# A change to a kernel

A Trainium2 kernel in raw Bass. Each change is traced through the code before it is run; then its result is given, and at the end why.

## The inputs

From the reference program:

~~~python
D_MODEL = 1024
BATCH = 1
SEQ = 512
DEPTH = 2
MEM_LEN = 256
D_FF = 2816
CONV_CH = 256
CONV_W = 31
SC_CH = 256
SC_W = 3
N_HEADS = 8
HEAD_DIM = 64
ATT_W = N_HEADS * HEAD_DIM
IDX_HEADS = 4
IDX_DIM = 64
TOPK_MAX = 256
Q_BLOCK = 128
ROPE_THETA = 10000.0
XA_HEADS = 4
XA_DIM = D_MODEL // XA_HEADS
MIX_W = CONV_CH + SC_CH + ATT_W
SPLIT_SIZES = (CONV_CH, CONV_CH,
               SC_CH, SC_CH, SC_CH,
               ATT_W, ATT_W, ATT_W,
               IDX_HEADS * IDX_DIM, IDX_DIM, IDX_HEADS)
N_IN = sum(SPLIT_SIZES)
SPLIT_POINTS = tuple(int(v) for v in np.cumsum(SPLIT_SIZES)[:-1])
IDX_SCALE = (IDX_HEADS ** -0.5) * (IDX_DIM ** -0.5)
RET_HEADS = 4
RET_QK_DIM = 64
RET_V_DIM = 128
RET_CHUNK = 128
DIFF_HEADS = 4
DIFF_HEAD_DIM = 64
DIFF_V_DIM = 2 * DIFF_HEAD_DIM
FFN_HIDDEN = ((int(math.ceil(8 * D_MODEL / 3)) + 255) // 256) * 256
NORM_EPS = 1e-6
RET_Q_W = RET_HEADS * RET_QK_DIM
RET_V_W = RET_HEADS * RET_V_DIM
DIFF_V_W = DIFF_HEADS * DIFF_V_DIM
def setup_inputs(seed=0):
    out = dict(first_inputs(seed))
    for name, value in second_inputs(seed + 1).items():
        if name != "x":
            out[name + "_2"] = value
    return out
def setup_inputs(seed=0):
    import zlib
    import numpy as np
    out = dict(_drawn_inputs(seed))
    spreads = {}
    factors = {'ffn1_norm': 3.291,
     'conf_ln_g': 4.903,
     'conf_ln_b': 4.841,
     'xa_norm': 8.0,
     'mem_norm': 8.0,
     'ffn2_norm': 5.337,
     'final_norm': 3.314,
     'ret_norm_2': 17.005,
     'diff_norm_2': 12.894,
     'ffn_norm_2': 2.979,
     'final_norm_2': 8.119}
    for name, (base, spread) in spreads.items():
        noise = np.random.default_rng([zlib.crc32(name.encode()), seed]).standard_normal(out[name].shape)
        drawn = base * np.exp(spread * noise) if base else spread * noise
        out[name] = __import__('jax').numpy.asarray(drawn.astype(out[name].dtype))
    for name, factor in factors.items():
        out[name] = (out[name] * factor).astype(out[name].dtype)
    return out
~~~

## The kernel

This version passes the check below. Parts that the changes do not touch are left out, as marked.

~~~python
import math
from contextlib import ExitStack, contextmanager
import numpy as np
import concourse.bass as bass
from concourse import mybir
F32 = mybir.dt.float32
F32R = mybir.dt.float32r
I32 = mybir.dt.int32
ACT = mybir.ActivationFunctionType
ALU = mybir.AluOpType
AX_X = mybir.AxisListType.X
P = 128
S = 512
D = 1024
F = 2816
KT = D // P
# ... lines 17 to 19 left out
CH = KT * P
# ... lines 21 to 24 left out
TAPS, SC_TAPS = 31, 3
# ... lines 26 to 28 left out
MADE, ADDED = 2 * TAPS, 2 * TAPS - 2
# ... lines 30 to 34 left out
C_ID, C_ONE, C_ROT, C_DIST, C_NEG, C_DEC, C_BIG, C_INV = 0, 128, 256, 384, 896, 1408, 1920, 2048
# ... lines 36 to 57 left out
N_FFN = 2 * F_TILES + KT * len(F_GROUPS)
# ... lines 59 to 108 left out
class Chain:
    def __init__(self, sem):
        self.sem, self.base, self.k = sem, 0, 0
    def done(self, eng, ins):
        ins.then_inc(self.sem, 1)
        self.k += 1
        eng.wait_ge(self.sem, self.base + self.k)
# ... lines 116 to 123 left out
def two_blocks(nc, A, out):
    ctx = ExitStack()
    with ctx:
        def sb(name, shape, dt=F32):
            return ctx.enter_context(nc.sbuf_tensor(name, shape, dt))
        def sem(name):
            return ctx.enter_context(nc.semaphore(name))
        x = sb("x", [P, KT * S])
# ... lines 132 to 137 left out
        small = sb("small", [P, 128])
        mem = sb("mem", [P, 16140])
        with ExitStack() as operands:
            u_hi, u_lo, h_hi, h_lo = (
                operands.enter_context(nc.sbuf_tensor(n, [P, KT * S], F32R)) for n in ("u_hi", "u_lo", "h_hi", "h_lo"))
        spare = sb("spare", [P, 4 * KT * S])
        U_HI, U_LO, H_HI = 0, KT, 2 * KT
        bank = [ctx.enter_context(nc.psum_tensor(f"bank{i}", [P, S], F32)) for i in range(8)]
# ... lines 146 to 153 left out
        def view(at, n):
            return mem[:, at:at + n]
        def tile(t, k, n=1):
            if isinstance(k, int):
                return t[:, k * S:(k + n) * S]
            return t[:, bass.ds(k * S, n * S)]
        def col(k):
            return par[:, k:k + 1] if isinstance(k, int) else par[:, bass.ds(k, 1)]
        def f32(ap):
            return ap.bitcast(F32)
        ident, rot = const[:, C_ID:C_ID + P], const[:, C_ROT:C_ROT + P]
        ones = const[:, C_ONE:C_ONE + P]
        one = const[:, C_ONE:C_ONE + 1]
        y_buf = [view(13572, S), view(14084, S)]
        square, diag = y_buf
        rope_t = view(14596, S)
        sumsq = rope_t
        conv = [view(15108, S), view(15620, S)]
        gate_t, tanh_t, up_t = view(0, S), view(S, S), view(2 * S, S)
# ... lines 173 to 178 stand in the diff
        q_t, k_t, v_t = view(0, 2048), view(2048, 2048), view(4096, 2048)
        work = [view(6144 + WTILES[t], P * (t + 1)) for t in range(NQ)]
        pt = [[view(7424 + 1664 * i, 2048) for i in range(2)],
              [spare[:, U_LO * S + 1664 * i:U_LO * S + 1664 * i + 2048] for i in range(2)]]
        q_idx = [view(7424 + S * h, S) for h in range(2)]
        a_pad = [view(9472 + (PAD + S) * i, PAD + S) for i in range(2)]
        k_idx = view(10556, S)
        tap_t = [tile(spare, H_HI + 6 + i) for i in (0, 1, KT, KT + 1)]
        rot_c, rot_s, rstd_2 = (tile(spare, H_HI + i) for i in (4, 5, KT + 4))
        relu_t = [view(8448 + S * i, S) for i in range(2)]
        c_pad = [view(11520 + (SC_PAD + S) * i, SC_PAD + S) for i in range(2)]
        b_gate = [view(12548 + S * i, S) for i in range(2)]
        yb_t = [view(10752, S), b_gate[0]]
        sc_t = tap_t[0]
        qx = view(0, 4096)
        km, vm = view(4096, 2048), view(6144, 2048)
        mem_in = view(8192, 2048)
        ptx = [view(10240 + 1024 * i, 1024) for i in range(2)]
        dq_t, dk_t, dv_t = view(0, 1024), view(1024, 1024), view(2048, 2048)
        rq_t, rk_t, rv_t = view(4096, 1024), view(5120, 1024), view(6144, 2048)
        d_pt = [view(8192 + P * (t * (t + 1) // 2), P * (t + 1)) for t in range(NQ)]
        d_s = [[view(9472 + P * (t * (t + 1) + j * (t + 1)), P * (t + 1)) for j in range(2)] for t in range(NQ)]
        bias_t = view(12032, S)
        decay_t = [view(12544 + S * i, S) for i in range(2)]
        sd = [[view(13572 + 1280 * e + S * j - P * (j * (j - 1) // 2), S - j * P) for j in range(NQ)] for e in range(2)]
        tanh_g = [view(S * i, S) for i in range(2)]
        gate_s = [tile(spare, H_HI + h) for h in range(4)]
        z_t = [tile(spare, 3 * KT + h) for h in range(4)]
        d_z, r_z = cos_t, [sin_t, z_t[3]]
        x_in = view(0, 4096)
        par_in = view(8192, G_N)
        pos_i = view(9216, S).bitcast(I32)
        ang, turns, cos_half, x_sq = view(9728, S), view(10752, S), view(11264, S), view(11776, NQ * D)
        lam_in = view(10240, 2 * 4 * 64)
        y_out = tile(spare, U_HI, KT)
        z_in = view(2048, 4096)
        j_sq, j_sum = view(2048, 4096), view(6144, S)
        j_diag, j_scale = y_buf[0], conv[1]
        neg_max = [small[:, i:i + 1] for i in range(8)]
        row_sum = [small[:, 8 + i:9 + i] for i in range(8)]
        row_inv = [small[:, 16 + i:17 + i] for i in range(8)]
        var, inv = small[:, 24:28], small[:, 28:32]
        ln_var, ln_inv = small[:, 32:36], small[:, 36:40]
        w_idx = small[:, 40:56]
        max8 = small[:, 56:64]
        d_var, r_var = small[:, 64:80], small[:, 80:96]
        minus_half = small[:, 96:112]
        neg_lam = small[:, 112:114]
        lam_s = small[:, 114:118]
        half_pi = small[:, 118:119]
        mem_var, mem_inv = small[:, 120:122], small[:, 122:124]
# ... lines 230 to 234 left out
        S_BANK, T_BANK = (4, 5, 3), (6, 7)
        raw_in = [sem(f"raw_in{i}") for i in range(RING)]
        setup_in, x_landed, mem_landed, stored = sem("setup_in"), [sem(f"x_landed{t}") for t in range(NQ)], sem("mem_landed"), sem("stored")
        j_squared, j_diag_set, j_bc, j_set, z_rounded = (sem(n) for n in ("j_squared", "j_diag_set", "j_bc", "j_set", "z_rounded"))
        y_scaled = [sem(f"y_scaled{t}") for t in range(NQ)]
        first_in, par_in_set, x_squared = sem("first_in"), sem("par_in_set"), sem("x_squared")
        rounded = sem("rounded")
        split = sem("split")
        tiles = sem("tiles")
        taken = sem("taken")
        u_rounded, u_ready = sem("u_rounded"), sem("u_ready")
        sq_sum = sem("sq_sum")
        stat_mm, stat_var, stat_inv, stat_diag, stat_bc, rstd_set = (
            sem(n) for n in ("stat_mm", "stat_var", "stat_inv", "stat_diag", "stat_bc", "rstd_set"))
        x_set, x_tr = sem("x_set"), sem("x_tr")
        par_tr, par_set, tab_set, pool_set = sem("par_tr"), sem("par_set"), sem("tab_set"), sem("pool_set")
        tab_sin = sem("tab_sin")
        f_tanh, f_prod, f_rounded, f_ready = sem("f_tanh"), sem("f_prod"), sem("f_rounded"), sem("f_ready")
        rot_mm, roped = sem("rot_mm"), sem("roped")
        k_low = sem("k_low")
        wi_tr, wi_set = sem("wi_tr"), sem("wi_set")
        idx_mm, idx_relu, idx_add = sem("idx_mm"), sem("idx_relu"), sem("idx_add")
        pads, a_tanh, a_glu = sem("pads"), sem("a_tanh"), sem("a_glu")
        tap_made, tap_added = sem("tap_made"), sem("tap_added")
        y_made, y_rounded, y_ready = sem("y_made"), sem("y_rounded"), sem("y_ready")
        v_mm, v_set = sem("v_mm"), sem("v_set")
        ln_mean, ln_cent, ln_sq, ln_mm, ln_v, ln_i, ln_d, ln_bc, ln_y, ln_z, ln_t = (
            sem(n) for n in ("ln_mean", "ln_cent", "ln_sq", "ln_mm", "ln_v", "ln_i", "ln_d", "ln_bc", "ln_y", "ln_z", "ln_t"))
# ... lines 263 to 268 stand in the diff
        r_mm, r_dec, dec_set, rpv_mm, g_tanh, al_set = (
            sem(n) for n in ("r_mm", "r_dec", "dec_set", "rpv_mm", "g_tanh", "al_set"))
        d_squared, d_var_set, d_inv_set, d_scaled, d_tr = (
            sem(n) for n in ("d_squared", "d_var_set", "d_inv_set", "d_scaled", "d_tr"))
        r_squared, r_var_set, r_inv_set, r_scaled, r_tr, r_out, r_gated, r_rounded, r_ready = (
            sem(n) for n in ("r_squared", "r_var_set", "r_inv_set", "r_scaled", "r_tr", "r_out", "r_gated", "r_rounded", "r_ready"))
        chain_v, chain_a, chain_p = sem("chain_v"), sem("chain_a"), sem("chain_p")
        W = {n: A[n].rearrange("l (k p) n -> l p k n", p=P) for n in (
            "ffn1_w_gate", "ffn1_w_up", "ffn1_w_down", "w_in", "w_out", "xa_wq", "xa_wkv", "xa_wo",
            "ffn2_w_gate", "ffn2_w_up", "ffn2_w_down", "w_in_2", "w_out_2", "w_gate_2", "w_up_2", "w_down_2")}
        block = ctx.enter_context(nc.Block())
        @block.sync
        def _(sp_e):
            def load(p, w, l, k0, kn, c, width=P):
                sp_e.wait_ge(split, p.no + 1)
                dst = raw[:, p.slot, 0:kn * P].rearrange("p (k n) -> p k n", n=P)[:, :, 0:width]
                cols = slice(c, c + width) if isinstance(c, int) else bass.ds(c, width)
                sp_e.dma_start(dst, w[l, :, k0:k0 + kn, cols]).then_inc(raw_in[p.slot], 16)
            def load_ffn(n, l, gate, up, down, ahead=0):
                for f0, fn in F_GROUPS:
                    with sp_e.Fori(0 if f0 else ahead, fn // 2) as i:
                        for j in range(4):
                            load(At(n + j, i), W[up if j % 2 else gate], l, 0, KT, (i * 2 + (f0 + j // 2)) * P)
# ... lines 292 to 296 left out
            def load_plain(n, l, name, chunks, first=0, values=False):
                with sp_e.Fori(0, chunks // 4) as i:
                    for j in range(4):
                        load(At(n + j, i), W[name], l, 0, KT, (i * 4 + (first + (swapped(n + j, j) if values else j))) * P)
            sp_e.dma_start(const[:, 0:2 * P], A["consts"][:, 0:2 * P]).then_inc(first_in, 16)
            sp_e.dma_start(par_in[0:2 * KT, 0:P], A["ffn1_norm"].rearrange("l (i c) -> (l i) c", c=P)).then_inc(first_in, 16)
            for t in range(NQ):
                sp_e.dma_start(x_in[:, t * D:(t + 1) * D], A["x"][0, t * P:(t + 1) * P, :]).then_inc(x_landed[t], 16)
            for j in range(4):
                load(At(j), W["ffn1_w_up" if j % 2 else "ffn1_w_gate"], 0, 0, KT, j // 2 * P)
# ... lines 307 to 325 left out
            for l in range(2):
                n = L1_AT[l]
                load_ffn(n, l, "ffn1_w_gate", "ffn1_w_up", "ffn1_w_down", ahead=1 - l)
                for c in range(N_IN1):
                    first, width = IN1[c if c < C_V else C_V + swapped(n + O_MIX + c, c - C_V)]
                    load(At(n + O_MIX + c), W["w_in"], l, 0, KT, first, width)
# ... lines 332 to 343 left out
            for l in range(2):
                n = L2_AT[l]
                for c in range(24):
                    load(At(n + c), W["w_in_2"], l, 0, KT, IN2[c] * P)
# ... lines 348 to 354 left out
        def _(pe):
            mm = nc.tensor.matmul
            def chunk(p, rhs_hi, rhs_lo, kn=KT, last=None, n=S, ks=None, order=None, to=None, after=None):
# ... lines 358 to 366 left out
                for k in ks:
# ... lines 368 to 372 left out
                    mm(o, w_hi[:, s, w], rhs_hi[:, r], start=k == order[0], stop=False)
                    mm(o, w_hi[:, s, w], rhs_lo[:, r], start=False, stop=False)
                    ins = mm(o, w_lo[:, s, w], rhs_hi[:, r], start=False, stop=k == order[-1])
                if ks[-1] == order[-1]:
                    ins.then_inc(tiles, 1)
            def stat(q):
                pe.wait_ge(sq_sum, 8 * q)
                for t in range(NQ):
                    ins = mm(bank[7][:, t:t + 1], sumsq[:, t * P:(t + 1) * P], one, start=True, stop=True)
                if q == 8:
                    for t in range(NQ):
                        ins = mm(bank[7][:, NQ + t:NQ + t + 1], j_sum[:, t * P:(t + 1) * P], one, start=True, stop=True)
                ins.then_inc(stat_mm, 1)
            def spread(q):
                pe.wait_ge(stat_diag, q + 1)
                mm(bank[7][:, :], ones, diag, start=True, stop=True).then_inc(stat_bc, 1)
# ... lines 389 to 397 left out
            def result_transpose(k):
# ... lines 399 to 401 left out
                for t in range(NQ):
                    ins = nc.tensor.transpose(bank[4 + k % 2][:, t * P:(t + 1) * P], z_in[:, k * S + t * P:k * S + (t + 1) * P], ident)
                ins.then_inc(x_tr, 1)
            def ffn(n, q, f, end=False):
                for g, (f0, fn) in enumerate(F_GROUPS):
                    if g == 0:
                        if not q:
                            for k in range(KT):
                                pe.wait_ge(u_ready, k + 1)
                                chunk(At(n), u_hi, u_lo, ks=range(k, k + 1))
                        for j in range(0 if q else 1, 4):
                            first_two(At(n + j), q, j)
                            if not q and j == 1:
                                pe.wait_ge(par_in_set, 16 * 15)
                                for t in range(3):
                                    ins = nc.tensor.transpose(bank[6][:, t * P:(t + 1) * P], par_in[:, t * P:(t + 1) * P], ident)
# ... lines 418 to 425 left out
                    if end and g == len(F_GROUPS) - 1:
                        for k in range(KT):
# ... lines 428 to 446 left out
            def rotate(r0, r, n, src, rows=P):
# ... lines 448 to 450 left out
                mm(bank[R_BANK[r % 2]][0:rows, :], rot[0:rows, 0:rows], src[0:rows, :], start=True, stop=True).then_inc(rot_mm, 1)
            def transposes(e, src, blocks, to, width=P):
                for j in range(blocks):
                    ins = nc.tensor.transpose(bank[to][:, j * P:(j + 1) * P], src[:, j * P:(j + 1) * P], ident)
                ins.then_inc(e, 1)
            def values(p, hi, lo, blocks, outs, last, n=S, after=None):
# ... lines 457 to 462 left out
                for t, o in zip(blocks, outs):
                    for k in range(KT):
                        u = slice(k * n + t * P, k * n + (t + 1) * P)
                        mm(o, hi[:, u], two_slots(w_hi, p, k), start=k == 0, stop=False)
                        mm(o, hi[:, u], two_slots(w_lo, p, k), start=False, stop=False)
                        ins = mm(o, lo[:, u], two_slots(w_hi, p, k), start=False, stop=k == KT - 1)
# ... lines 469 to 476 left out
            nc.tensor.transpose(bank[3][:, 0:2 * KT], par_in[0:2 * KT, 0:P], const[0:2 * KT, C_ID:C_ID + 2 * KT]).then_inc(par_tr, 1)
            for t in range(NQ):
                pe.wait_ge(x_landed[t], 16)
            for k in range(KT):
                if k >= 4:
                    pe.wait_ge(x_set, k - 3)
                for t in range(NQ):
                    ins = nc.tensor.transpose(bank[4 + k % 4][:, t * P:(t + 1) * P],
                                              x_in[:, t * D + k * P:t * D + (k + 1) * P], ident)
                ins.then_inc(x_tr, 1)
            for l in range(2):
# ... lines 488 to 491 left out
                for c in range(C_V2):
# ... lines 493 to 512 left out
                    if 3 <= p < 6:
                        for i in range(4 * p - 12, 4 * p - 8):
# ... lines 515 to 518 left out
                            mm(bank[I_BANK[i % 4]][:, 0:P * (t + 1)], q_idx[h // 2][rows, t * P:(t + 1) * P],
                               k_idx[rows, 0:P * (t + 1)], start=True, stop=True).then_inc(idx_mm, 1)
                s0, t0 = SCORES1 * l, TRANS1 * l
                pe.wait_ge(roped, r0 + ROPES)
                pe.wait_ge(taken, n0 + C_V2 + RING)
                def pv_pair(c):
                    pe.wait_ge(t_set, t0 + 8 * c + 8)
# ... lines 526 to 529 left out
                    for j in range(NQ):
                        for e in range(2):
                            at = j * S + 64 * (2 * c + e)
                            ins = mm(turned[2][64 * e:64 * e + 64, j * P:S], v_t[:, at:at + 64],
                                     pt[c % 2][e][:, j * S:j * 3 * P + S], start=j == 0, stop=j == NQ - 1)
                    ins.then_inc(pv_mm, 1)
                for i in range(16 + LAG + 2):
                    if i < 16:
                        c, t = i // 4, i % 4
                        if i >= 2:
                            pe.wait_ge(s_min, s0 + i - 1)
                        for e in range(2):
                            rows = slice(64 * e, 64 * e + 64)
                            ins = mm(turned[D_BANK[i % 2][e]][:, 0:P * (t + 1)], q_t[rows, c * S + t * P:c * S + (t + 1) * P],
                                     k_t[rows, c * S:c * S + P * (t + 1)], start=True, stop=True)
                        ins.then_inc(s_mm, 1)
                    if i == 1:
                        for c in (C_V2, C_V2 + 1):
# ... lines 548 to 558 stand in the diff
                        pe.wait_ge(taken, n0 + N_IN1 + RING)
                        pe.wait_ge(tap_added, ADDED * (l + 1))
                        mm(turned[3][:, :], ones, conv[0], start=True, stop=False)
                        mm(turned[3][:, :], ones, conv[1], start=False, stop=True).then_inc(ln_mean, 1)
                    if i == 9:
                        pe.wait_ge(ln_sq, 2 * l + 2)
                        for t in range(NQ):
                            for c in range(2):
                                ins = mm(turned[3][:, t:t + 1], y_buf[c][:, t * P:(t + 1) * P], one, start=c == 0, stop=c == 1)
                        ins.then_inc(ln_mm, 1)
                    if i == 12:
                        pe.wait_ge(ln_d, l + 1)
                        mm(turned[3][:, :], ones, rope_t, start=True, stop=True).then_inc(ln_bc, 1)
                pe.wait_ge(y_ready, 4 * l + 4)
                plain(L + O_OUT, 8, h_hi, h_lo, last=(o_ready, PV1 * l + 4))
                q = 4 * l + 2
                for c in range(8):
# ... lines 576 to 579 left out
                    if 2 <= c < 6:
# ... lines 581 to 584 left out
                        for k in range(2):
                            for t in range(2):
                                ins = nc.tensor.transpose(bank[S_BANK[r % 2]][:, (2 * k + t) * P:(2 * k + t + 1) * P],
                                                          mem_in[:, t * D + (2 * r + k) * P:t * D + (2 * r + k + 1) * P], ident)
# ... lines 589 to 595 left out
                s0, t0 = SCORES1 * l + 16, TRANS1 * l + 32
                pe.wait_ge(taken, n0 + 8 + RING)
                pe.wait_ge(v_set, 10 * l + 10)
                for i in range(16 + LAG + 2):
                    if i < 16:
                        h, t = i // 4, i % 4
                        if i >= 3:
                            pe.wait_ge(p_exp, s0 + i - 2)
                        for c in range(2):
                            ins = mm(turned[S_BANK[i % 3]][:, 0:MEM], qx[:, (2 * h + c) * S + t * P:(2 * h + c) * S + (t + 1) * P],
# ... lines 606 to 608 left out
                    if 0 <= n < 16:
                        pe.wait_ge(p_norm, s0 + n + 1)
                        if n >= 2:
                            pe.wait_ge(t_set, t0 + n - 1)
                        transposes(t_mm, px[n % 4], 2, T_BANK[n % 2])
                    if n >= 5 and n % 4 == 1:
                        h = n // 4 - 1
                        pe.wait_ge(t_set, t0 + 4 * h + 4)
                        for d in range(2):
                            if 2 * h + d >= 3:
                                pe.wait_ge(o_ready, PV1 * l + 4 + 2 * h + d - 2)
                            for j in range(2):
                                ins = mm(turned[(2 * h + d + 1) % 3][:, :], vm[:, j * D + (2 * h + d) * P:j * D + (2 * h + d + 1) * P],
# ... lines 622 to 625 left out
            for l in range(2):
# ... lines 627 to 629 left out
                s0, t0, pv0, o0 = 2 * SCORES1 + 16 * l, 2 * TRANS1 + 16 * l, 2 * PVMM1 + 16 * l, 2 * PV1 + 4 * l
# ... lines 631 to 640 left out
                def d_scores(i):
# ... lines 642 to 644 left out
                    if i:
                        pe.wait_ge(s_min, s0 + i)
                    at = h % 2 * S
                    for j in range(2):
                        rows = slice(64 * j, 64 * j + 64)
                        ins = mm(bank[4 + j][:, 0:P * (t + 1)], dq_t[rows, at + t * P:at + (t + 1) * P],
                                 dk_t[rows, at:at + P * (t + 1)], start=True, stop=True)
                    ins.then_inc(s_mm, 1)
                def d_transposes(i):
                    pe.wait_ge(p_norm, s0 + i + 1)
                    if i:
                        pe.wait_ge(t_set, t0 + i)
# ... lines 657 to 660 left out
                    transposes(t_mm, d_s[i % 4][0], i % 4 + 1, 6)
                def d_values(i):
                    h, t = divmod(i, NQ)
                    pe.wait_ge(t_set, t0 + i + 1)
# ... lines 665 to 671 left out
                    for j in range(t + 1):
                        ins = mm(bank[7][:, t * P:(t + 1) * P], d_pt[t][:, j * P:(j + 1) * P],
                                 dv_t[:, j * S + h * P:j * S + (h + 1) * P], start=j == 0, stop=j == t)
                    ins.then_inc(pv_mm, 1)
                def d_back(h):
                    pe.wait_ge(d_scaled, 4 * l + h + 1)
                    pe.wait_ge(t_set, t0 + min(4 * h + 6, 16))
                    transposes(d_tr, d_z, NQ, 6)
                def r_scores(r):
# ... lines 681 to 687 left out
                    for x_ in range(2):
                        rows = slice(64 * x_, 64 * x_ + 64)
                        ins = mm(r_bank[x_][:, 0:S - j * P], rk_t[rows, e * S + j * P:e * S + (j + 1) * P],
                                 rq_t[rows, e * S + j * P:(e + 1) * S], start=True, stop=True)
                    ins.then_inc(r_mm, 1)
                def r_values(h):
# ... lines 694 to 697 left out
                    for t in range(NQ):
                        for j in range(t + 1):
                            ins = mm(r_bank[x_][:, t * P:(t + 1) * P], sd[x_][j][:, (t - j) * P:(t - j + 1) * P],
                                     rv_t[:, j * S + h * P:j * S + (h + 1) * P], start=j == 0, stop=j == t)
                    ins.then_inc(rpv_mm, 1)
                def r_back(h):
                    pe.wait_ge(r_scaled, 4 * l + h + 1)
                    pe.wait_ge(s_min, s0 + 16)
# ... lines 706 to 708 left out
                for c in range(24):
# ... lines 710 to 723 left out
                    if l == 0 and c == 4:
                        pe.wait_ge(j_diag_set, 1)
                        pe.wait_ge(rstd_set, q + 1)
                        mm(bank[7][:, :], ones, j_diag, start=True, stop=True).then_inc(j_bc, 1)
# ... lines 728 to 770 left out
        def _(act):
            a = nc.scalar.activation
            chain = Chain(chain_a)
            def round_weights(p, ahead=RING):
# ... lines 775 to 777 left out
                a(w_hi[:, p.slot, :], raw[:, p.slot, :], ACT.Copy).then_inc(rounded, 1)
            def finish(q, k, gain):
                a(tile(u_hi, k), tile(x, k), ACT.Copy, scale=col(gain)).then_inc(u_rounded, 1)
            def keep_rstd(q):
                act.wait_ge(stat_bc, q + 1)
                a(rstd[:, :], bank[7][:, :], ACT.Copy).then_inc(rstd_set, 1)
# ... lines 784 to 786 left out
            def ffn(n, q, f, gain, more=True, joint=False):
                for g, (f0, fn) in enumerate(F_GROUPS):
                    def pair(p, f_at, h_at):
                        step(p)
                        act.wait_ge(taken, p.no + RING + 1)
                        a(tanh_t, gate_t, ACT.Tanh, scale=0.5).then_inc(f_tanh, 1)
                        step(p.plus(1))
                        act.wait_ge(f_prod, F_TILES * f + f_at + 1)
                        a(tile(h_hi, h_at), gate_t, ACT.Copy).then_inc(f_rounded, 1)
                    if g == 0:
# ... lines 797 to 801 left out
                        a(tanh_t, gate_t, ACT.Tanh, scale=0.5).then_inc(f_tanh, 1)
                        act.wait_ge(f_prod, F_TILES * f + 1)
                        a(tile(h_hi, 0), gate_t, ACT.Copy).then_inc(f_rounded, 1)
# ... lines 805 to 810 left out
                    def down(p, k, more):
# ... lines 812 to 815 left out
                        if end and joint:
                            a(tile(j_sq, k), tile(x, k), ACT.Square, scale=col(G_FINAL + k)).then_inc(j_squared, 1)
                    if end and not more:
                        for k in range(KT):
                            step(At(n + k), k < 4)
                            act.wait_ge(taken, n + k + RING + 1)
                            a(tile(z_in, k), tile(x, k), ACT.Copy, scale=col(gain + k)).then_inc(z_rounded, 1)
# ... lines 823 to 833 left out
            def values_stored(v0, n, c, dst, scales, to=None, more=True):
# ... lines 835 to 839 left out
                for t in (2,) if c % 2 else (0, 1):
                    at = t * S + c // 2 * 2 * P
                    a(dst[:, at:at + 2 * P], block_at(p, t, to), ACT.Copy, scale=scales[:, t:t + 1]).then_inc(v_set, 1)
# ... lines 843 to 845 left out
            for k in range(KT):
                act.wait_ge(x_tr, k + 1)
                a(tile(x, k), bank[4 + k % 4][:, :], ACT.Copy).then_inc(x_set, 1)
# ... lines 849 to 859 left out
            a(sin_t[:, :], cos_t[:, :], ACT.Sin, scale=0.5)
            a(cos_half, cos_t[:, :], ACT.Sin, scale=0.5, bias=half_pi).then_inc(tab_sin, 1)
# ... lines 862 to 865 left out
            for l in range(2):
# ... lines 867 to 870 left out
                for c in range(C_V2 + 1):
# ... lines 872 to 882 left out
                            a(relu_t[i % 2][:, 0:n], bank[I_BANK[i % 4]][:, 0:n], ACT.Relu).then_inc(idx_relu, 1)
                    if c in (C_AG, C_AG + 1):
                        act.wait_ge(taken, n0 + c + RING + 1)
                        a(y_buf[c % 2], y_buf[c % 2], ACT.Tanh, scale=0.5).then_inc(a_tanh, 1)
                    for n in taps_at(c):
                        i, j = n % 2, n // 2
                        if n < 2:
                            act.wait_ge(a_glu, 4 * l + i + 1)
                        if n >= 6:
                            act.wait_ge(tap_added, ADDED * l + n - 5)
                        w, src = col(G_DW + 2 * (TAPS * l + j) + i), a_pad[i][:, j:j + S]
                        if j == 0:
                            ins = a(conv[i], src, ACT.Identity, scale=w, bias=col(G_DWB + 2 * l + i))
                        else:
                            ins = a(tap_t[n % 4], src, ACT.Copy, scale=w)
                        ins.then_inc(tap_made, 1)
                    if C_V <= c < C_V2:
# ... lines 900 to 905 stand in the diff
                        if c >= 2 and t == 0:
                            act.wait_ge(pv_mm, PVMM1 * l + c - 1)
                        for e in range(2):
                            act.wait_ge(t_mm, t0 + 2 * n + e + 1)
                            a(pt[c % 2][e][:, t * P:t * P + (t + 1) * 3 * P].rearrange("p (j n) -> p j n", n=3 * P)[:, :, 0:P],
                              bank[T_BANK[e]][:, 0:(t + 1) * P].rearrange("p (j n) -> p j n", n=P), ACT.Copy)\
                                .then_inc(t_set, 1)
                    if i < 16:
                        b, t = i % 4, i % 4
                        act.wait_ge(s_min, s0 + i + 1)
                        for e in range(2):
                            p_ = pair_of(i)[e][:, 0:P * (t + 1)]
                            ins = a(p_, p_, ACT.Exp, bias=neg_max[2 * b + e], scale=-1.0, accum_out=row_sum[2 * b + e])
                        ins.then_inc(p_exp, 1)
                    if i in (0, 1):
                        values_stored(2 * l, n0 + C_V2 + i, 2 + i, v_t, inv, more=False)
                    if i in (3, 5):
                        step(At(n0 + C_V2 + i // 4))
                    if n >= 6 and n % 4 == 2:
                        g = n // 4 - 1
                        act.wait_ge(pv_mm, PVMM1 * l + g + 1)
                        a(tile(h_hi, 4 + g), turned[2][:, :], ACT.Copy).then_inc(o_rounded, 1)
                    if i in (8, 9):
                        act.wait_ge(y_made, 2 * l + i - 7)
                        a(tile(h_hi, i - 6), yb_t[i - 8], ACT.Copy).then_inc(y_rounded, 1)
                    if i in (14, 15):
                        c = i - 14
                        act.wait_ge(ln_y, 2 * l + 2)
                        a(conv[c], conv[c], ACT.Identity, scale=col(G_LNG + 2 * l + c), bias=col(G_LNB + 2 * l + c))\
                            .then_inc(ln_z, 1)
                        act.wait_ge(ln_z, 2 * l + c + 1)
                        a(y_buf[c], conv[c], ACT.Tanh, scale=0.5).then_inc(ln_t, 1)
                    if i in (17, 18):
                        c = i - 17
                        act.wait_ge(a_glu, 4 * l + 2 + c + 1)
                        a(tile(h_hi, c), conv[c], ACT.Copy, scale=0.5).then_inc(y_rounded, 1)
                plain_finish(L + O_OUT, 4 * l + 2, G_XA + 8 * l)
                q = 4 * l + 2
                for c in range(8):
# ... lines 945 to 952 left out
                    if 3 <= c < 7:
                        r = c - 3
                        act.wait_ge(mem_tr, 4 * l + r + 1)
                        for k in range(2 * r, 2 * r + 2):
                            a(h_hi[:, k * MEM:(k + 1) * MEM], bank[S_BANK[r % 2]][:, (k % 2) * MEM:(k % 2 + 1) * MEM],
                              ACT.Copy, scale=col(G_MEM + 8 * l + k)).then_inc(gm_rounded, 1)
# ... lines 959 to 961 left out
                for g in range(4):
                    p = At(L + O_KV + 8 + 2 * g)
                    act.wait_ge(tiles, p.no + 2)
                    a(vm[:, g * MEM:(g + 1) * MEM], bank[p.slot][:, 0:MEM], ACT.Copy).then_inc(v_set, 1)
                    step(p)
                    step(p.plus(1))
                s0, t0 = SCORES1 * l + 16, TRANS1 * l + 32
                for i in range(16 + LAG + 3):
                    n = i - LAG
                    if 0 <= n < 16:
                        h, t = n // 4, n % 4
                        act.wait_ge(t_mm, t0 + n + 1)
                        if h >= 2 and t == 0:
                            act.wait_ge(pv_mm, PVMM1 * l + 4 + h - 1)
                        a(ptx[h % 2].rearrange("p (j n) -> p j n", j=2)[:, :, t * P:(t + 1) * P],
                          bank[T_BANK[n % 2]][:, 0:2 * P].rearrange("p (j n) -> p j n", n=P), ACT.Copy).then_inc(t_set, 1)
                    if i < 16:
                        act.wait_ge(s_min, s0 + i + 1)
                        if i >= 4:
                            act.wait_ge(t_mm, t0 + i - 3)
                        a(px[i % 4], turned[S_BANK[i % 3]][:, 0:MEM], ACT.Exp, bias=neg_max[i % 4], scale=-1.0,
                          accum_out=row_sum[i % 4]).then_inc(p_exp, 1)
                    if n >= 3 and (n - 3) % 4 == 3:
                        h = (n - 3) // 4
                        act.wait_ge(pv_mm, PVMM1 * l + 4 + h + 1)
                        for d in range(2):
                            a(tile(h_hi, 2 * h + d), turned[(2 * h + d + 1) % 3][:, :], ACT.Copy).then_inc(o_rounded, 1)
                plain_finish(L + O_WO, 4 * l + 3, G_FFN2 + 8 * l)
                ffn(L + O_FFN2, 4 * l + 3, 2 * l + 1, G_JOINT if l else G_FFN1 + 8, joint=l == 1)
            for l in range(2):
# ... lines 992 to 994 left out
                s0, t0, pv0, o0 = 2 * SCORES1 + 16 * l, 2 * TRANS1 + 16 * l, 2 * PVMM1 + 16 * l, 2 * PV1 + 4 * l
                token_scale = inv if l else j_inv
                def decays(e):
                    if e:
                        act.wait_ge(r_dec, 8 * l + 4)
                    for x_ in range(2):
                        a(decay_t[x_], const[:, C_DEC:C_DEC + S], ACT.Exp, scale=LOG_GAMMA[2 * e + x_]).then_inc(dec_set, 1)
# ... lines 1002 to 1005 left out
                def scale_tokens(dst, src, by, e):
                    for t in range(NQ):
                        ins = a(dst[:, t * P:(t + 1) * P], src[:, t * P:(t + 1) * P], ACT.Copy, scale=by[:, t:t + 1])
                    ins.then_inc(e, 1)
                def d_copy(i):
                    act.wait_ge(t_mm, t0 + i + 1)
                    if i >= 4:
                        act.wait_ge(pv_mm, pv0 + i - 3)
                    a(d_pt[i % 4], bank[6][:, 0:P * (i % 4 + 1)], ACT.Copy).then_inc(t_set, 1)
                def d_exp(i):
                    act.wait_ge(s_min, s0 + i + 1)
                    for j in range(2):
                        p_ = d_s[i % 4][j]
                        ins = a(p_, p_, ACT.Exp, bias=neg_max[2 * (i % 4) + j], scale=-1.0, accum_out=row_sum[2 * (i % 4) + j])
# ... lines 1020 to 1023 left out
                def r_copy(h):
                    act.wait_ge(r_tr, 4 * l + h + 1)
                    a(z_t[h], bank[4 + h % 2][:, :], ACT.Copy, scale=col(G_RET + l)).then_inc(r_out, 1)
                def r_round(h):
                    act.wait_ge(r_gated, 4 * l + h + 1)
                    a(tile(h_hi, h), z_t[h], ACT.Copy).then_inc(r_rounded, 1)
                for c in range(24):
# ... lines 1031 to 1034 left out
                    if l == 0 and c == 4:
                        act.wait_ge(j_bc, 1)
                        a(j_scale, bank[7][:, :], ACT.Copy).then_inc(j_set, 1)
# ... lines 1038 to 1057 left out
                    if i >= 7 and i % 4 == 3:
                        h = (i - 7) // 4
                        act.wait_ge(d_tr, 4 * l + h + 1)
                        a(tile(h_hi, 4 + h), bank[6][:, :], ACT.Copy, scale=col(G_DIF + l)).then_inc(o_rounded, 1)
# ... lines 1062 to 1067 left out
                    if R_G <= c:
                        act.wait_ge(taken, L + c + RING + 1)
                        a(tanh_g[c % 2], gate_s[c - R_G], ACT.Tanh, scale=0.5).then_inc(g_tanh, 1)
# ... lines 1071 to 1088 left out
            for t in range(2):
                yt = y_out[:, t * D:(t + 1) * D]
                a(yt, yt, ACT.Copy, scale=inv[:, t:t + 1]).then_inc(y_scaled[t], 1)
        @block.vector
        def _(v):
            tt, ts, stt = nc.vector.tensor_tensor, nc.vector.tensor_scalar, nc.vector.scalar_tensor_tensor
# ... lines 1095 to 1098 left out
            def rest(dst_hi, dst_lo, src, scale, e):
                stt(dst_lo, src, scale, f32(dst_hi), ALU.mult, ALU.subtract).then_inc(e, 1)
# ... lines 1101 to 1103 left out
            def values_taken(v0, n, c, dst, scales, to=None, more=True):
# ... lines 1105 to 1107 left out
                ts(dst[:, at:at + 2 * P], block_at(p, 3, to), scales[:, 3:4], None, ALU.mult).then_inc(taken, 2)
# ... lines 1109 to 1111 left out
            def make_diag(values, to, e):
                for t in range(NQ):
                    ins = ts(to[:, t * P:(t + 1) * P], ident, values[:, t:t + 1], None, ALU.mult)
                ins.then_inc(e, 1)
            def norm_scale(q):
                v.wait_ge(stat_mm, q)
                ins = ts(var, bank[7][:, 0:NQ], 1.0 / D, EPS, ALU.mult, ALU.add)
                if q == 8:
                    chain.done(v, ins)
                    chain.done(v, nc.vector.reciprocal(j_var, var))
                    chain.done(v, stt(j_var, bank[7][:, NQ:2 * NQ], 1.0 / D, j_var, ALU.mult, ALU.mult))
                    ins = ts(j_var, j_var, EPS, None, ALU.add)
                ins.then_inc(stat_var, 1)
                v.wait_ge(stat_inv, q + 1)
                if q == 8:
                    chain.done(v, tt(j_inv, j_inv, inv, ALU.mult))
# ... lines 1128 to 1140 left out
            def ffn(n, q, f, gain, factor, more=True):
                for g, (f0, fn) in enumerate(F_GROUPS):
# ... lines 1143 to 1147 left out
                    def up(p, f_at, h_at):
# ... lines 1149 to 1151 left out
                        chain.done(v, stt(gate_t, tanh_t, 1.0, gate_t, ALU.add, ALU.mult))
# ... lines 1153 to 1173 left out
                    if end and not more:
                        for k in range(KT):
# ... lines 1176 to 1180 left out
                        for k in range(5, KT):
# ... lines 1182 to 1196 left out
            def normalise(i, p, s_at):
                v.wait_ge(p_exp, s_at + 1)
                chain.done(v, nc.vector.reciprocal(row_inv[i % 4], row_sum[i % 4]))
                ts(p, p, row_inv[i % 4], None, ALU.mult).then_inc(p_norm, 1)
# ... lines 1201 to 1203 left out
            nc.vector.tensor_copy(par[:, 0:2 * KT], bank[3][:, 0:2 * KT]).then_inc(par_set, 1)
            v.wait_ge(par_set, 1)
            for k in range(KT):
# ... lines 1207 to 1210 left out
            ts(var, var, 1.0 / D, EPS, ALU.mult, ALU.add).then_inc(stat_var, 1)
# ... lines 1212 to 1214 left out
            chain.done(v, nc.vector.tensor_copy(ang, pos_i))
            chain.done(v, ts(ang, ang, const[:, C_INV:C_INV + 1], None, ALU.mult))
            chain.done(v, ts(turns, ang, 1.0 / (2 * math.pi), ROUND, ALU.mult, ALU.add))
            chain.done(v, ts(turns, turns, ROUND, None, ALU.subtract))
            chain.done(v, stt(ang, turns, -TWO_PI[0], ang, ALU.mult, ALU.add))
            chain.done(v, stt(ang, turns, -TWO_PI[1], ang, ALU.mult, ALU.add))
            stt(cos_t[:, :], turns, -TWO_PI[2], ang, ALU.mult, ALU.add).then_inc(tab_set, 1)
            v.wait_ge(tab_sin, 1)
            chain.done(v, stt(cos_t[:, :], sin_t[:, :], -2.0, sin_t[:, :], ALU.mult, ALU.mult))
            chain.done(v, ts(cos_t[:, :], cos_t[:, :], 1.0, None, ALU.add))
            stt(sin_t[:, :], sin_t[:, :], 2.0, cos_half, ALU.mult, ALU.mult).then_inc(tab_set, 1)
            for i in range(2):
                pr = lam_in[:, 2 * i * P:(2 * i + 1) * P]
                chain.done(v, tt(pr, pr, lam_in[:, (2 * i + 1) * P:(2 * i + 2) * P], ALU.mult))
                ins = nc.vector.tensor_reduce(lam_s[:, 2 * i:2 * i + 2], pr.rearrange("p (l d) -> p l d", l=2), AX_X, ALU.add)
                if i == 0:
                    chain.done(v, ins)
            ins.then_inc(par_set, 1)
            v.wait_ge(tab_sin, 2)
            chain.done(v, tt(neg_lam, lam_s[:, 2:4], lam_s[:, 0:2], ALU.subtract))
            for l in range(2):
                chain.done(v, ts(neg_lam[:, l:l + 1], neg_lam[:, l:l + 1], -LAM_INIT[l], None, ALU.add))
            v.wait_ge(par_tr, 2)
            chain.done(v, nc.vector.tensor_copy(par[:, 2 * KT:G_N], bank[6][:, 2 * KT:G_N]))
            ts(par[:, G_DW:G_DWB], par[:, G_DW:G_DWB], 0.5, None, ALU.mult)
            for l in range(2):
                ts(par[:, G_DIF + l:G_DIF + l + 1], par[:, G_DIF + l:G_DIF + l + 1], 1.0 - LAM_INIT[l], None, ALU.mult)
            tt(par[:, G_JOINT:G_JOINT + KT], par[:, G_FINAL:G_FINAL + KT], par[:, G_ATTN2:G_ATTN2 + KT], ALU.mult)\
                .then_inc(par_set, 1)
            v.wait_ge(par_set, 3)
            for l in range(2):
# ... lines 1246 to 1260 left out
                def top_rounds(first, last):
                    for n in range(first, min(last, 3 * ROUNDS)):
                        w = work[1 + n // ROUNDS]
                        chain.done(v, nc.vector.max(max8, w))
                        chain.done(v, nc.vector.match_replace(w, max8, w, TAKEN))
                def take(c):
# ... lines 1267 to 1279 left out
                    elif c < C_BH:
                        if c == C_CG:
                            for i in range(2):
                                chain.done(v, nc.vector.memset(c_pad[i][:, 0:SC_PAD], 0.0))
# ... lines 1284 to 1296 left out
                for c in range(C_V2):
# ... lines 1298 to 1301 left out
                    if c == 1:
# ... lines 1303 to 1305 left out
                        chain.done(v, tt(rot_c, rstd[:, :], cos_t[:, :], ALU.mult))
                        take(0)
                    if c == 2:
                        combine(0, 0, k_idx, rows=64)
                        v.wait_ge(wi_tr, l + 1)
                        ts(w_idx, bank[7][:, 0:16], 1.0 / 16, None, ALU.mult).then_inc(wi_set, 1)
# ... lines 1312 to 1344 left out
                def mask_of(t):
                    ts(work[t], work[t], TAKEN / 2, BIG, ALU.is_gt, ALU.mult).then_inc(masked, 1)
                mask_of(1)
                mask_of(2)
                s0, t0 = SCORES1 * l, TRANS1 * l
                for i in range(16 + LAG + 4):
                    if i == 3:
                        values_taken(10 * l, n0 + C_V2 + 1, 3, v_t, inv, more=False)
                    if i < 16:
                        t, b = i % 4, i % 4
                        n = P * (t + 1)
                        v.wait_ge(s_mm, s0 + i + 1)
                        if i >= 4:
                            v.wait_ge(t_mm, t0 + 2 * (i - 4) + 2)
                        if 0 < i < 4:
                            v.wait_ge(masked, 3 * l + t)
                        mask = work[t] if t else const[:, C_BIG:C_BIG + P]
                        for e in range(2):
                            ins = nc.vector.tensor_tensor_reduce(
                                pair_of(i)[e][:, 0:n], turned[D_BANK[i % 2][e]][:, 0:n], mask, 1.0, BIG,
# ... lines 1365 to 1377 stand in the diff
                        mask_of(3)
                    if i in (4, 6):
                        rest_of_weights(At(n0 + C_V2 + i // 2 - 2))
                    n = i - LAG
                    if n >= 7 and n % 4 == 3:
                        g = n // 4 - 1
                        v.wait_ge(o_rounded, PV1 * l + g + 1)
                        rest(tile(h_hi, 4 + g), tile(h_lo, 4 + g), turned[2][:, :], 1.0, o_ready)
                    if i in (10, 11):
                        c = i - 10
                        v.wait_ge(y_rounded, 4 * l + c + 1)
                        rest(tile(h_hi, 2 + c), tile(h_lo, 2 + c), yb_t[c], 1.0, y_ready)
                    if i == 7:
                        v.wait_ge(ln_mean, l + 1)
                        for c in range(2):
                            stt(conv[c], turned[3][:, :], -1.0 / 256, conv[c], ALU.mult, ALU.add).then_inc(ln_cent, 1)
                    if i == 10:
                        v.wait_ge(ln_mm, l + 1)
                        ts(ln_var, turned[3][:, 0:NQ], 1.0 / 256, LN_EPS, ALU.mult, ALU.add).then_inc(ln_v, 1)
# ... lines 1397 to 1413 left out
                for c in range(8):
# ... lines 1415 to 1422 left out
                    if c == 1:
                        v.wait_ge(mem_i, l + 1)
                        for t in range(2):
                            mt = mem_in[:, t * D:(t + 1) * D]
                            ins = ts(mt, mt, mem_inv[:, t:t + 1], None, ALU.mult)
# ... lines 1428 to 1448 left out
                s0 = SCORES1 * l + 16
                for i in range(16 + LAG + 3):
                    if i < 16:
                        v.wait_ge(s_mm, s0 + i + 1)
                        nc.vector.tensor_reduce(neg_max[i % 4], turned[S_BANK[i % 3]][:, 0:MEM], AX_X, ALU.min).then_inc(s_min, 1)
                    if 1 <= i < 17:
                        normalise(i - 1, px[(i - 1) % 4], s0 + i - 1)
# ... lines 1456 to 1464 left out
            for l in range(2):
# ... lines 1466 to 1468 left out
                s0, t0, o0 = 2 * SCORES1 + 16 * l, 2 * TRANS1 + 16 * l, 2 * PV1 + 4 * l
# ... lines 1470 to 1483 left out
                def d_reduce(i):
                    h, t = divmod(i, NQ)
                    n = P * (t + 1)
                    if t == 0:
                        chain.done(v, stt(bias_t, const[:, C_DIST:C_DIST + S], SLOPE[h], const[:, C_NEG:C_NEG + S],
                                          ALU.mult, ALU.subtract))
                    if i >= 4:
                        v.wait_ge(t_mm, t0 + i - 3)
                    v.wait_ge(s_mm, s0 + i + 1)
# ... lines 1493 to 1496 left out
                def d_normalise(i):
                    b = i % 4
                    p0, p1 = d_s[b]
                    r0_, r1_ = row_inv[2 * b], row_inv[2 * b + 1]
                    v.wait_ge(p_exp, s0 + i + 1)
                    chain.done(v, nc.vector.reciprocal(small[:, 16 + 2 * b:18 + 2 * b], small[:, 8 + 2 * b:10 + 2 * b]))
                    chain.done(v, ts(r1_, r1_, neg_lam[:, l:l + 1], None, ALU.mult))
                    chain.done(v, ts(p1, p1, r1_, None, ALU.mult))
                    stt(p0, p0, r0_, p1, ALU.mult, ALU.add).then_inc(p_norm, 1)
# ... lines 1506 to 1515 left out
                def variance(sums, e):
                    ts(sums, sums, 1.0 / P, EPS, ALU.mult, ALU.add).then_inc(e, 1)
                def gate(h):
                    v.wait_ge(g_tanh, 4 * l + h + 1)
                    chain.done(v, stt(gate_s[h], tanh_g[h % 2], 1.0, gate_s[h], ALU.add, ALU.mult))
# ... lines 1521 to 1585 left out
            ts(var, bank[7][:, 0:NQ], 1.0 / D, EPS, ALU.mult, ALU.add).then_inc(stat_var, 1)
            v.wait_ge(stat_inv, 13)
            v.wait_ge(x_set, 24)
            for t in range(2, NQ):
                yt = y_out[:, t * D:(t + 1) * D]
                ts(yt, yt, inv[:, t:t + 1], None, ALU.mult).then_inc(y_scaled[t], 1)
        @block.gpsimd
        def _(pool):
            tt, ts = nc.gpsimd.tensor_tensor, nc.gpsimd.tensor_scalar
            chain = Chain(chain_p)
            def add_square(k):
                chain.done(pool, tt(square, tile(x, k), tile(x, k), ALU.mult))
# ... lines 1598 to 1625 left out
            for l in range(2):
# ... lines 1627 to 1634 left out
                for c in range(4, N_IN1):
                    for n in taps_at(c):
# ... lines 1637 to 1639 left out
                        if n >= 4:
                            pool.wait_ge(tap_added, ADDED * l + n - 3)
                        tt(conv[n % 2], conv[n % 2], tap_t[n % 4], ALU.add).then_inc(tap_added, 1)
                pool.wait_ge(taken, n0 + C_Q + RING)
                pool.wait_ge(tap_added, ADDED * (l + 1))
# ... lines 1645 to 1703 left out
~~~

## The check

Each version is built for the chip and then run in the instruction-level simulator with its race detector on. The run must end, and the outputs must be finite and agree with the reference within bounds. A version can fail by a data race, a semaphore race, a deadlock, NaN or inf, wrong values, a read of memory that it has not written, or a refusal by the build. The simulator fills memory that was never written with NaN and refuses most reads of bytes that still belong to an earlier tile.

## Change 1, to the kernel above

~~~diff
--- before.py
+++ after.py
@@ -173,6 +173,9 @@
         pair_s = [[tile(spare, U_HI + 2 * b + i) for i in range(2)] for b in range(4)]
         early_s = [[spare[:, S * k + at:S * k + at + P * (i + 1)] for k, at in to]
                    for i, to in enumerate((((H_HI, 0), (H_HI, P)), ((H_HI + 1, 0), (H_HI + 1, 2 * P)), ((3 * KT, 0), (3 * KT + 1, 0))))]
+        inv_of = [[o[:, P * e:P * e + P] for e in range(2)] for o in (
+            view(11264, 2 * P), spare[:, (3 * KT + 7) * S:(3 * KT + 7) * S + 2 * P],
+            spare[:, (3 * KT + 7) * S + 2 * P:(3 * KT + 8) * S], spare[:, U_LO * S + 3328:U_LO * S + 3328 + 2 * P])]
         def pair_of(i):
             return early_s[i] if i < 3 else pair_s[i % 4]
         px = [tile(spare, U_HI + 4 + i)[:, 0:MEM] for i in range(4)]
@@ -263,6 +266,7 @@
         masked = sem("masked")
         s_mm, s_min, p_exp, p_norm, t_mm, t_set, pv_mm = (
             sem(n) for n in ("s_mm", "s_min", "p_exp", "p_norm", "t_mm", "t_set", "pv_mm"))
+        inv_set, inv_diag = sem("inv_set"), sem("inv_diag")
         o_rounded, o_ready = sem("o_rounded"), sem("o_ready")
         mem_sq, mem_v, mem_i, mem_n, mem_tr, gm_rounded, gm_ready = (
             sem(n) for n in ("mem_sq", "mem_v", "mem_i", "mem_n", "mem_tr", "gm_rounded", "gm_ready"))
@@ -548,11 +552,14 @@
                             values_half(n0 + c, c - C_V, u_hi, u_lo)
                     n = i - LAG
                     if 0 <= n < 16:
-                        pe.wait_ge(p_norm, s0 + n + 1)
+                        pe.wait_ge(inv_diag, 16 * l + n + 1)
                         for e in range(2):
                             if n:
                                 pe.wait_ge(t_set, t0 + 2 * (n - 1) + e + 1)
-                            transposes(t_mm, pair_of(n)[e], n % 4 + 1, T_BANK[e])
+                            for j in range(n % 4 + 1):
+                                ins = mm(bank[T_BANK[e]][:, j * P:(j + 1) * P], pair_of(n)[e][:, j * P:(j + 1) * P],
+                                         inv_of[n % 4][e], start=True, stop=True)
+                            ins.then_inc(t_mm, 1)
                     if n >= 5 and n % 4 == 1:
                         pv_pair(n // 4 - 1)
                     if i == 6:
@@ -900,6 +907,16 @@
                         values_stored(2 * l, n0 + c, c - C_V, v_t, inv)
                 s0, t0 = SCORES1 * l, TRANS1 * l
                 for i in range(16 + LAG + 3):
+                    n = i - 2
+                    if 0 <= n < 16:
+                        if n == 0:
+                            act.wait_ge(tap_added, ADDED * (l + 1))
+                        act.wait_ge(inv_set, 16 * l + n + 1)
+                        if n >= 4:
+                            act.wait_ge(t_mm, t0 + 2 * (n - 4) + 2)
+                        for e in range(2):
+                            ins = a(inv_of[n % 4][e], ident, ACT.Copy, scale=row_inv[2 * (n % 4) + e])
+                        ins.then_inc(inv_diag, 1)
                     n = i - LAG
                     if 0 <= n < 16:
                         c, t = n // 4, n % 4
@@ -1365,13 +1382,11 @@
                                 ALU.add, ALU.min, neg_max[2 * b + e])
                         ins.then_inc(s_min, 1)
                     if 1 <= i < 17:
-                        b, n = (i - 1) % 4, P * ((i - 1) % 4 + 1)
+                        b = (i - 1) % 4
                         v.wait_ge(p_exp, s0 + i)
-                        chain.done(v, nc.vector.reciprocal(small[:, 16 + 2 * b:18 + 2 * b], small[:, 8 + 2 * b:10 + 2 * b]))
-                        for e in range(2):
-                            p_ = pair_of(i - 1)[e][:, 0:n]
-                            ins = ts(p_, p_, row_inv[2 * b + e], None, ALU.mult)
-                        ins.then_inc(p_norm, 1)
+                        if i > 4:
+                            v.wait_ge(inv_diag, 16 * l + i - 4)
+                        nc.vector.reciprocal(small[:, 16 + 2 * b:18 + 2 * b], small[:, 8 + 2 * b:10 + 2 * b]).then_inc(inv_set, 1)
                     if i < len(LATE_ROUNDS):
                         top_rounds(rounds_before(C_V2 - 1) + sum(LATE_ROUNDS[:i]), rounds_before(C_V2 - 1) + sum(LATE_ROUNDS[:i + 1]))
                     if i == 2:
~~~

### Trace

**Step 1. The diff, in order.**
- Hunk 1: adds `inv_of`, four pairs of [128, 128] fp32 tiles. One pair is in `mem` at 11264, two are in `spare` tile 3*KT+7, and one is in `spare` at U_LO*S+3328.
- Hunk 2: adds semaphores `inv_set` and `inv_diag`.
- Hunk 3, PE self-attention: the wait on `p_norm` becomes a wait on `inv_diag`. The transposes into `T_BANK` (banks 6, 7) become matmuls with `inv_of[n % 4][e]` as moving operand.
- Hunk 4, ScalarE: builds the diagonals from `ident` scaled by `row_inv`, then increments `inv_diag`.
- Hunk 5, VectorE: the in-place scaling and `then_inc(p_norm, 1)` go. The reciprocal now increments `inv_set`.

**Step 2. Arithmetic of the new matmul.** A matmul gives lhsT.T @ rhs. Output [m, q] = sum over k of p[k, m] * diag[k, q] = p[q, m] * inv[q]. That is the transposed, normalised block, as before. Both operands are fp32 in SBUF, K = 128, N = 128, and the output is inside one 2 KiB bank. Each j writes its own 128 columns with `start=True`. Clearing the bank's written-bits does not alter data, and no block accumulates later, so this is sound.

**Step 3. Is `inv_of[0]` free?** It covers mem columns 11264..11520. `yb_t[0]` is 10752..11264 and `c_pad[0]` begins at 11520. `pt[0][1]` begins at 9088 and its nominal view ends at 11136. `k_idx` ends at 11068. The setup names at 11264 (`cos_half`) are finished before layer 0. No live neighbour overlaps.

**Step 4. Does `inv_of[3]` hit `pt[1][1]`?** The nominal view of `pt[1][1]` is U_LO*S+1664..3712, which contains 3328..3584. The bytes really touched: ScalarE writes at t*128 + j*384 for 128 columns, at most 384+1152+128 = 1664. PE reads `j*S:j*3*P+S`, and for j = 3 that is 1536..1664. So the used part ends at U_LO*S+3328, exactly where `inv_of[3]` starts. The overlap is nominal only.
The same bytes are also old `u_lo` tile 6, which the late values chunks read. The first write is n = 3, at ScalarE i = 5, after `inv_set` 4. VectorE gives that at i = 4, after `values_taken` at i = 3, whose inner waits are left out. ScalarE itself ran `values_stored` at i = 0, 1.

**Step 5. `inv_of[1]` and `inv_of[2]`.** Tile 3*KT+7 is `tap_t[3]`, since H_HI+6+KT+1 = 3*KT+7. ScalarE waits `tap_added` ≥ ADDED*(l+1) at n = 0, so the Pool reads are done. Later the tile is `h_lo` tile 7, written by `rest` for g = 3 at n = 19, after `o_rounded`, which follows `pv_mm` and hence all transposing matmuls. `early_s` uses tiles 3*KT and 3*KT+1, elsewhere.

**Step 6. New handshake, first trips.** VectorE i = 1: waits `p_exp` 1, reciprocal, `inv_set` = 1. ScalarE i = 2: n = 0, waits `inv_set` 1, writes two diagonals, `inv_diag` = 1. PE at i = LAG waits `inv_diag` 1.
Reuse at n = 4: ScalarE waits `t_mm` t0+2, both increments of n = 0, before rewriting pair 0. VectorE i = 5 rewrites `row_inv` pair 0 after `inv_diag` 1, the ScalarE read of n = 0. Last: n = 15 at ScalarE i = 17; VectorE i = 16 waits `inv_diag` 12, the count after n = 11. Layer 1 adds 16 on both sides. Both semaphores have one incrementing engine.

**Step 7. Removed waits.** The second diagonal's completion is carried by one increment on the last activation; ScalarE's queue is strict FIFO. The removed `chain.done` also dropped counts on `chain_v`, but `Chain.k` is counted at build time, so it stays consistent. Could the exponentials reach PE incomplete? `inv_set` follows `p_exp`, and `inv_diag` follows `inv_set`, so the link holds. `row_sum` pair b is rewritten at exp n+4, and ScalarE had already waited `inv_set` n+1, so the reciprocal's read is complete. Reuse of score tiles still waits `t_mm` through `v.wait_ge(t_mm, s... 2 * (i - 4) + 2)` in the reduce.

**Step 8. Who else counts on `p_norm`?** The removed block gave 16 increments per layer. Printed users left are the cross-attention pair and the block-2 differential pair. In cross-attention PE does `pe.wait_ge(p_norm, s0 + n + 1)` with `s0, t0 = SCORES1 * l + 16, TRANS1 * l + 32`. The diff changes none of these lines.
For l = 0, s0 = 16 whatever SCORES1 is, so n = 0 needs `p_norm` ≥ 17. The base 16 stood for the self-attention increments, which no longer exist. Now `p_norm` is 0 on entry.

**Step 9. Can the cross-attention increments reach 17 alone?** `normalise` runs for i = 1..16, giving 16 at the most in layer 0. Each needs `p_exp`, then `s_min`, then `s_mm` from PE. PE stops at i = LAG, having issued scores only for indices 0..LAG, so VectorE can normalise LAG+1 tiles at best and then waits `s_mm` for ever. Even with all 16, 16 < 17. The `p_norm` increments of layer 1 and of block 2 come later in VectorE's program order. ScalarE likewise waits `t_mm` t0+1 that PE never gives. A left-out line cannot have replaced the lost 16, since every altered line is in the diff.

**Step 10. Anything before it?** The self-attention loop, the output projection and the kv loads use `t_mm`, `s_min`, `p_exp` and `t_set` with unchanged counts: PE still increments `t_mm` twice per n. Nothing printed there fails. The differential transposes, also waiting `p_norm` from `s0`, would be short too, but are not reached.

**Step 11. Weighing.** The new buffers and the diagonal handshake close. The lost `p_norm` increments leave PE waiting for 17 in layer 0's cross-attention on every schedule. The forecast is a hang there, ahead of any output.

Verdict before the run: it deadlocks (chance of passing: 3 in 100).

### Result

The version deadlocked.

~~~text
DeadlockException: Deadlock detected!
simulate(): machine quiescent with 46 timeline(s) still parked — deadlock:
  core 0 I-16223: parked on SemWait { wait: SyncWait { sync_type: semaphore, id: 181, ant_name: Some("t_mm"), wait_mode: sem_ge_imm, wait_value: Some(33), wait_reg: None }, receive_overhead_ns: 8 }
  core 0 I-21684: parked on SemWait { wait: SyncWait { sync_type: semaphore, id: 177, ant_name: Some("s_mm"), wait_mode: sem_ge_imm, wait_value: Some(21), wait_reg: None }, receive_overhead_ns: 7 }
[cut]
~~~

## Trying a fix

Steps 8 and 9 found this fault. ScalarE's `t_mm` 33 is `t0 + 1` with `t0 = 32`; VectorE's `s_mm` 21 is `s0 + i + 1` with `s0 = 16`, `i = 4`. PE's own line is cut. The reciprocal must supply the lost `p_norm` counts.

~~~diff
--- before.py
+++ after.py
@@ -267,5 +267,5 @@
         s_mm, s_min, p_exp, p_norm, t_mm, t_set, pv_mm = (
             sem(n) for n in ("s_mm", "s_min", "p_exp", "p_norm", "t_mm", "t_set", "pv_mm"))
-        inv_set, inv_diag = sem("inv_set"), sem("inv_diag")
+        inv_diag = sem("inv_diag")
         o_rounded, o_ready = sem("o_rounded"), sem("o_ready")
         mem_sq, mem_v, mem_i, mem_n, mem_tr, gm_rounded, gm_ready = (
@@ -912,5 +912,5 @@
                         if n == 0:
                             act.wait_ge(tap_added, ADDED * (l + 1))
-                        act.wait_ge(inv_set, 16 * l + n + 1)
+                        act.wait_ge(p_norm, s0 + n + 1)
                         if n >= 4:
                             act.wait_ge(t_mm, t0 + 2 * (n - 4) + 2)
@@ -1387,5 +1387,5 @@
                         if i > 4:
                             v.wait_ge(inv_diag, 16 * l + i - 4)
-                        nc.vector.reciprocal(small[:, 16 + 2 * b:18 + 2 * b], small[:, 8 + 2 * b:10 + 2 * b]).then_inc(inv_set, 1)
+                        nc.vector.reciprocal(small[:, 16 + 2 * b:18 + 2 * b], small[:, 8 + 2 * b:10 + 2 * b]).then_inc(p_norm, 1)
                     if i < len(LATE_ROUNDS):
                         top_rounds(rounds_before(C_V2 - 1) + sum(LATE_ROUNDS[:i]), rounds_before(C_V2 - 1) + sum(LATE_ROUNDS[:i + 1]))
~~~

Sixteen self-attention increments return to `p_norm`, so the cross-attention and differential waits meet their old bases. ScalarE waits with the base `s0` that PE used before the change, and VectorE remains the only incrementing engine. The diagonals keep their handshake and buffers. The remaining risk is a fault that the hang hid: an overlap of `inv_of` with a left-out use, in layer 1 above all. A pass is likely. Chance of passing: 85 in 100.

The patched version passed the check.

The run confirms that the restored `p_norm` counts end the hang and that no second fault shows in the check; the patched version was not run on a chip. The patch cures the fault: the reciprocal now raises the semaphore whose later bases assume it. It gives up only the separate semaphore `inv_set`; the diagonals, their buffers and `inv_diag` stay, and so does the order they had.

## Why change 1 failed

A cumulative wait needs every increment its base assumes. The rule comes from the code: before the change, the in-place scaling's `then_inc(p_norm, 1)` supplied 16 per layer, which protected the later bases.

A chip would hang too: the wait is unsatisfiable by the code, and the Trainium skill's hang page lists such waits as a cause.

The trace in hindsight. The cause was reached, and step 8 decided it.

Step 9 is false in "VectorE can normalise LAG+1 tiles at best": at i = LAG+1 the `s_mm` wait comes before `normalise(i - 1, ...)`, so LAG tiles, here 3.

Step 7 is false in its quote `v.wait_ge(t_mm, s... 2 * (i - 4) + 2)`: the line reads `v.wait_ge(t_mm, t0 + 2 * (i - 4) + 2)`.

Step 4 left `inv_of[3]` over old `u_lo` bytes resting on left-out waits. The patched version keeps those buffers and passes, which settles it for the check only. The shortage in the differential transposes named in step 10 is gone there too, since the 16 per layer return.

To carry over. When a change drops increments of a semaphore, as when a handshake moves to a new one, look up every later wait on that semaphore whose base counts those increments, in later phases and layers too. Then either restore the increments, as the patch does, or lower those bases to match.
